# A change to a kernel

A Trainium2 kernel in Tile. Each change is traced through the code before it is run; then its result is given, and at the end why.

## The inputs

From the reference program:

~~~python
D_MODEL = 1024
BATCH = 1
SEQ = 512
DEPTH = 2
GRID_W = 64
CTX_LEN = 256
HEAD_DIM = 64
BRANCH_W = 256
N_BRANCH = 4
A_Q_HEADS = 4
A_KV_HEADS = 2
D_Q_HEADS = 4
D_KV_HEADS = 2
FNET_GROUPS = 4
SGU_GROUPS = 4
GROUP_W = 64
CHUNK = 128
Q_BLOCK = 128
WINDOW = 128
ROPE_BASE = 10000.0
EPS = 1e-6
KV_W = 128
IN_SIZES = (BRANCH_W, KV_W, KV_W, BRANCH_W,
            BRANCH_W, KV_W, KV_W, BRANCH_W,
            BRANCH_W, BRANCH_W,
            BRANCH_W, BRANCH_W, BRANCH_W)
IN_W = 9 * BRANCH_W + 4 * KV_W
kernel_name = "hybrid_prefix_dit_block"
_drawn_inputs = setup_inputs
def setup_inputs(seed: int = 0) -> dict:
    key = jax.random.key(seed)
    ks = jax.random.split(key, 24)
    f32 = jnp.float32
    nrm = lambda k, shape, s: jax.random.normal(k, shape, f32) * s
    return {
        'x': nrm(ks[0], (BATCH, SEQ, D_MODEL), 1.0),
        'c': nrm(ks[1], (BATCH, D_MODEL), 1.0),
        'ctx': nrm(ks[2], (BATCH, CTX_LEN, D_MODEL), 1.0),
        'c_ctx': nrm(ks[3], (D_MODEL,), 1.0),
        'norm_w': 1.0 + nrm(ks[4], (DEPTH, D_MODEL), 0.02),
        'w_ada': nrm(ks[5], (DEPTH, D_MODEL, 3 * D_MODEL), 0.5 * D_MODEL ** -0.5),
        'b_ada': nrm(ks[6], (DEPTH, 3 * D_MODEL), 0.02),
        'w_in': nrm(ks[7], (DEPTH, D_MODEL, IN_W), D_MODEL ** -0.5),
        'qn_a': 1.0 + nrm(ks[8], (DEPTH, HEAD_DIM), 0.02),
        'kn_a': 1.0 + nrm(ks[9], (DEPTH, HEAD_DIM), 0.02),
        'qn_d': 1.0 + nrm(ks[10], (DEPTH, HEAD_DIM), 0.02),
        'kn_d': 1.0 + nrm(ks[11], (DEPTH, HEAD_DIM), 0.02),
        'sink_d': nrm(ks[12], (DEPTH, D_Q_HEADS), 0.5),
        'w_fnet': nrm(ks[13], (DEPTH, FNET_GROUPS, GROUP_W, GROUP_W), GROUP_W ** -0.5),
        'w_sp': nrm(ks[14], (DEPTH, SGU_GROUPS, CHUNK, CHUNK), CHUNK ** -0.5),
        'b_sp': 1.0 + nrm(ks[15], (DEPTH, SGU_GROUPS, CHUNK), 0.02),
        'w_br': nrm(ks[16], (DEPTH, N_BRANCH, BRANCH_W, D_MODEL), BRANCH_W ** -0.5),
        'w_merge': nrm(ks[17], (DEPTH, D_MODEL, N_BRANCH * D_MODEL), D_MODEL ** -0.5),
        'b_merge': nrm(ks[18], (DEPTH, N_BRANCH * D_MODEL), 0.02),
        'w_out': nrm(ks[19], (DEPTH, D_MODEL, D_MODEL), D_MODEL ** -0.5),
    }
def setup_inputs(seed=0):
    import zlib
    import numpy as np
    out = dict(_drawn_inputs(seed))
    spreads = {}
    factors = {'ctx': 5.779,
     'norm_w': 8.0,
     'b_ada': 3.632,
     'qn_a': 8.0,
     'kn_a': 8.0,
     'qn_d': 8.0,
     'kn_d': 8.0,
     'sink_d': 8.0,
     'b_sp': 8.0,
     'b_merge': 8.0}
    for name, (base, spread) in spreads.items():
        noise = np.random.default_rng([zlib.crc32(name.encode()), seed]).standard_normal(out[name].shape)
        drawn = base * np.exp(spread * noise) if base else spread * noise
        out[name] = jnp.asarray(drawn.astype(out[name].dtype))
    for name, factor in factors.items():
        out[name] = (out[name] * factor).astype(out[name].dtype)
    return out
~~~

## The kernel

This version passes the check below. Parts that the changes do not touch are left out, as marked.

~~~python
import numpy as np
import concourse.bass as bass
from concourse import mybir
dt = mybir.dt
F32 = dt.float32
F32R = dt.float32r
BF16 = dt.bfloat16
AF = mybir.ActivationFunctionType
ALU = mybir.AluOpType
AX = mybir.AxisListType
P = 128
D = 1024
KT = 8
NL = 512
# ... lines 15 to 24 stand in the diff
(B_K1, B_K2, B_QA1, B_QA2, B_V0, B_V1, B_QD1, B_QD2, B_AZ, B_DZ, B_CV0, B_CV1,
 B_CU, B_CZ, B_BF, B_BZ) = (0, 1, 2, 3, 4, 5, 6, 7, 8, 10, 12, 13, 14, 16, 18, 20)
NBLK = 22
R_A, R_D, R_B, R_C = 0, 1, 2, 3
S_BADA, S_NORM, S_BM, S_QK, S_SINK, S_N = 0, 24, 32, 64, 70, 74
C_ID, C_BONE, C_N = (0, 128, 256)
def hybrid_trunk(tc, xt, cv, crow, win, wst, wkv, wm, wo, wada, wadat, sm, bsp, wsp, wfn, kc, krope, kmask,
                 kdft, dfl, dfc, out):
    nc = tc.nc
    V = nc.vector
    A = nc.scalar
    G = nc.gpsimd
    T = nc.tensor
    from contextlib import ExitStack
    with ExitStack() as es:
        def pool(name, bufs, space=bass.MemoryType.SB):
            return es.enter_context(tc.tile_pool(name=name, bufs=bufs, space=space))
        pc = pool("const", 1)
        pools = {"h": pool("h", 16), "k": pool("k", 10), "m": pool("m", 2), "z": pool("z", 4),
                 "yb": pool("yb", 8), "sc": pool("sc", 3), "p": pool("p", 3)}
        pq = pool("q", 4)
        pw = pool("w", 3)
# ... lines 47 to 52 left out
        def tl(tag, name, dtype=F32):
            return pools[tag].tile([P, NT], dtype, name=name, tag=tag)
        def quad(name):
            return pools["m"].tile([P, 4, NT], F32, name=name, tag="m")
        def bank(name, tag="mm"):
            return psum[tag].tile([P, 512], F32, name=name, tag=tag)
# ... lines 59 to 61 left out
        def run(g):
            for _ in g:
                pass
# ... lines 65 to 67 left out
        for kk in range(KT):
# ... lines 69 to 71 left out
            xin.append(xq[:, kk % 4])
        k = pc.tile([P, C_N], F32, name="kconst")
        nc.sync.dma_start(k, kc)
        smts, mods = [], []
        for l in range(DEPTH):
            smts.append(pc.tile([P, S_N], F32, name=f"sm{l}"))
            mods.append(pc.tile([P, 24, 2], F32, name=f"mod{l}"))
        nc.sync.dma_start(smts[0], sm[0])
        ident = k[:, C_ID:C_ID + P]
        bone = k[:, C_BONE:C_BONE + P]
        cth = pc.tile([P, KT, 2], F32, name="cth")
        A.activation(cth, craw, AF.Tanh, scale=0.5)
        V.tensor_scalar(cth, cth, 0.5, 0.5, op0=ALU.mult, op1=ALU.add)
        cpad = tl("k", "cpad")[:, :KT * 32].rearrange("p (k c) -> p k c", c=32)
# ... lines 86 to 138 stand in the diff
                T.matmul(d, wh, xh[:, c0:c1], start=first and op, stop=False)
                T.matmul(d, wh, xl[:, c0:c1], start=False, stop=False)
            for d, c0, c1, op, cl in dsts:
                T.matmul(d, wl, xh[:, c0:c1], start=False, stop=last and cl)
        def mmp(dsts, wh, wl, xs, k0, total):
            for d, c0, c1, op, cl in dsts:
                for i, (xh, xl) in enumerate(xs):
                    q = slice(i * P, (i + 1) * P)
                    mm3([(d, c0, c1, op, cl)], wh[:, q], wl[:, q], xh, xl, k0 + i == 0, k0 + i == total - 1)
                    yield 1.27 * (c1 - c0)
        def split(full, cs, name, tag):
            hi, lo = tl(tag, name + "h", F32R), tl(tag, name + "l", F32R)
            A.copy(hi[:, cs], full[:, cs])
            G.tensor_sub(lo[:, cs], full[:, cs], hi[:, cs].bitcast(F32))
            return hi, lo
        def rsqrt(y, v, t, cs):
            A.activation(y[:, cs], v[:, cs], AF.Abs_reciprocal_sqrt)
            A.activation(t[:, cs], y[:, cs], AF.Square)
            V.scalar_tensor_tensor(out=t[:, cs], in0=t[:, cs], scalar=-0.5, in1=v[:, cs],
                                   op0=ALU.mult, op1=ALU.mult)
# ... lines 159 to 167 left out
        def ada_tile(j):
            acc = bank(f"ada{j}", "t")
            for k0 in (0, 4):
                w = pq.tile([P, 4, 256], F32, name=f"aw{j}_{k0}", tag="q")
                nc.sync.dma_start(w, wada[j, :, k0:k0 + 4])
                for i in range(4):
                    c = 32 * i
                    T.matmul(acc[c:c + 32, :256], cpad[:, k0 + i, :], w[:, i],
                             start=(k0 == 0), stop=(k0 == 4), tile_position=(0, c))
            yield
            asb = tl("sc", f"asb{j}")
            A.copy(asb[:, :256], acc[:, :256])
            tp = bank(f"atp{j}", "t")
            for i in range(2):
                T.transpose(tp[:, i * P:(i + 1) * P], asb[:, i * P:(i + 1) * P], ident)
            red = small(f"ared{j}", 4).rearrange("p (i v) -> p i v", v=2)
            V.tensor_reduce(out=red, in_=tp[:, :2 * P].rearrange("p (i g c) -> p i c g", g=4, c=32)[:, :, 0:2, :],
                            op=ALU.add, axis=AX.X)
            V.tensor_tensor(out=mods[0][:, j:j + 9:8, :], in0=red,
                            in1=smts[0][:, S_BADA + j:S_BADA + j + 9:8].unsqueeze(2).to_broadcast([P, 2, 2]),
                            op=ALU.add)
            mk_a(0, slice(j, j + 1))
            yield
# ... lines 191 to 209 stand in the diff
                    macc[l] = pc.tile([P, 24, 2, 2], F32, name=f"macc{l}", tag="macc")
# ... lines 211 to 227 stand in the diff
        class Norm:
            def __init__(self, l, name, cs, tag):
                self.l, self.name, self.cs, self.tag = l, name, cs, tag
            def tiles(self):
                if self.tag == "m":
                    q = quad(f"nq{self.name}")
                    return [q[:, i] for i in range(4)]
                return [tl(self.tag, f"nq{i}{self.name}") for i in range(4)]
            def square(self, kk, x, on_pe=False):
                cs = self.cs
                if on_pe:
                    if kk == 0:
                        self.tiles_()
                    s = tl("yb", f"sq{self.name}{kk}")
                    A.activation(s[:, cs], x[:, cs], AF.Square)
# ... lines 243 to 257 left out
            def tiles_(self):
                acc, self.v, self.t, self.r = self.tiles()
                c0, c1 = self.cs.start, self.cs.stop
# ... lines 261 to 270 left out
            def rstd(self):
# ... lines 272 to 277 left out
                for q in self.parts:
                    rsqrt(self.r, self.v, self.t, q)
            def apply(self, kk, x, hi, lo):
                cs = self.cs
                t = tl("sc", f"hx{self.name}{kk}")
                for v, q0, q1 in ((0, max(cs.start, NC), cs.stop), (1, max(cs.start, 0), min(cs.stop, NC))):
                    if q0 < q1:
                        q, sh = slice(q0, q1), mods[self.l][:, kk, v:v + 1]
                        V.scalar_tensor_tensor(out=t[:, q], in0=x[:, q], scalar=amuls[self.l][:, kk, v:v + 1],
                                               in1=self.r[:, q], op0=ALU.mult, op1=ALU.mult)
                        A.activation(hi[:, q], t[:, q], AF.Identity, bias=sh)
                        V.scalar_tensor_tensor(out=lo[:, q], in0=t[:, q], scalar=sh, in1=hi[:, q].bitcast(F32),
                                               op0=ALU.add, op1=ALU.subtract)
        def htiles(l):
            return ([tl("h", f"hh{l}_{kk}", F32R) for kk in range(KT)],
                    [tl("h", f"hl{l}_{kk}", F32R) for kk in range(KT)])
        ALLC, LATC = slice(0, NT), slice(NC, NT)
        n0 = Norm(0, "0", ALLC, "k")
        for kk in range(KT):
# ... lines 297 to 304 stand in the diff
        wraws = []
        def wst_load(kk):
            wraws.append(tl("z", f"ws{kk}"))
            nc.sync.dma_start(wraws[kk][:, :512], wst[kk])
        run(ada_tile(0))
        for kk in range(KT):
            wst_load(kk)
            n0.apply(kk, xin[kk], hh[kk], hl[kk])
            if kk + 1 < KT:
                ada = ada_tile(kk + 1)
                next(ada)
                if kk:
                    run(ada)
            wh, wl = tl("yb", f"wsh{kk}", F32R), tl("yb", f"wsl{kk}", F32R)
            A.copy(wh[:, :512], wraws[kk][:, :512])
            G.tensor_sub(wl[:, :512], wraws[kk][:, :512], wh[:, :512].bitcast(F32))
            if kk == 0:
                lat4 = [bank(f"st{b}", "mm" if b < 3 else "o") for b in range(4)]
                ctx4 = pps.tile([P, 1024], F32, name="stc", tag="s")
            for b in range(4):
                ws = slice(b * P, (b + 1) * P)
                mm3([(lat4[b], NC, NT, True, True),
                     (ctx4[:, b * NC:(b + 1) * NC], 0, NC, b % 2 == 0, b % 2 == 1)],
# ... lines 328 to 334 stand in the diff
        nc.scalar.dma_start(mraw[:, :2 * P], kmask)
        V.tensor_copy(kb[:, P:], mraw[:, :2 * P])
        for l in range(DEPTH):
            last = l == DEPTH - 1
            WC = LATC if last else ALLC
            QT = [2, 3, 4, 5] + ([] if last else [0, 1])
            segs = [(NC, NT)] + ([] if last else [(0, NC)])
            smt, mod = smts[l], mods[l]
            bmh = pc.tile([P, 32], F32, name=f"bmh{l}", tag="bmh")
            V.tensor_scalar(bmh, smt[:, S_BM:S_BM + 32], 0.5, None, op0=ALU.mult)
            nsink = pc.tile([P, 4], F32, name=f"ns{l}")
            V.tensor_scalar(nsink, smt[:, S_SINK:S_SINK + 4], -1.0, None, op0=ALU.mult)
            def proj(name, cols=None):
                cols = cols or segs
                dst = [(bank(f"p{c0}_{name}{l}")[:, :c1 - c0], c0, c1, True, True) for c0, c1 in cols]
                for k0 in (0, 4):
                    wh, wl = wnext()
                    yield from mmp(dst, wh, wl, list(zip(hh, hl))[k0:k0 + 4], k0, KT)
                return [d[:3] for d in dst]
            def vproj(name, toks, sink):
                accs = [bank(f"v_{name}{l}_{i}", "o" if name == "v" and i == 0 else "mm") for i in toks[::2]]
                for pc_i in range(4):
                    wh, wl = wnext()
                    for i in range(2):
                        kk = pc_i * 2 + i
                        wv_h = wh[:, i * 256:(i + 1) * 256]
                        wv_l = wl[:, i * 256:(i + 1) * 256]
                        for j, t in enumerate(toks):
                            ts_ = slice(t * P, (t + 1) * P)
                            dst = accs[j // 2][:, (j % 2) * 256:(j % 2) * 256 + 256]
                            T.matmul(dst, hh[kk][:, ts_], wv_h, start=(kk == 0 and j % 2 == 0),
                                     stop=False)
                            T.matmul(dst, hh[kk][:, ts_], wv_l, start=False, stop=False)
                            T.matmul(dst, hl[kk][:, ts_], wv_h, start=False,
                                     stop=(kk == KT - 1 and j % 2 == 1))
                            if j % 2:
# ... lines 371 to 376 stand in the diff
                    if pairs:
                        self.s, self.t = (pq.tile([P, 2, NT], F32, name=f"st{i}{name}", tag="q") for i in range(2))
                    else:
                        q = quad(f"st{name}")
                        self.s, self.t = q[:, 0:2], q[:, 2:4]
                def take(self, i, parts):
                    for pst, q0, q1 in parts:
                        A.activation(self.s[:, i, q0:q1], pst, AF.Square)
                        V.tensor_scalar(self.t[:, i, q0:q1], pst, smt[:, self.col + i:self.col + i + 1], None,
                                        op0=ALU.mult)
                def finish(self):
                    cs, name = self.cs, self.name
                    s, t = self.s, self.t
# ... lines 390 to 395 stand in the diff
                    v = s[:, 1]
                    for q0 in range(cs.start, cs.stop, 512):
                        q1 = min(cs.stop, q0 + 512)
                        ss = bank(f"ss{name}{q0}", "t")
                        T.matmul(ss[:, :q1 - q0], bone, s[:, 0, q0:q1], start=True, stop=True)
                        V.tensor_scalar(v[:, q0:q1], ss[:, :q1 - q0], 1.0 / 64, EPS,
                                        op0=ALU.mult, op1=ALU.add)
# ... lines 403 to 405 left out
                    V.tensor_mul(t[:, :, cs], t[:, :, cs], both(r[:, cs]))
                    G.tensor_mul(s[:, 1, L], t[:, 1, L], sin)
                    V.tensor_mul(s[:, 0, L], t[:, 0, L], sin)
                    V.tensor_mul(t[:, :, L], t[:, :, L], both(cos))
                    V.tensor_add(t[:, 1, L], t[:, 1, L], s[:, 0, L])
                    V.tensor_sub(t[:, 0, L], t[:, 0, L], s[:, 1, L])
                    y = pools["m"].tile([P, 4, NT], F32R, name=f"y{name}", tag="m")
                    for i in (1, 0):
                        A.copy(y[:, i, cs], t[:, i, cs])
# ... lines 415 to 424 left out
            def stack_k(res, y, cs, br, name):
                for kv in range(2):
                    pair = []
                    src = 64 * br + 32 * kv
# ... lines 429 to 492 left out
            def transp(p, kts, tagn):
                pt = tl("p", f"pt{tagn}")
                for g0 in range(0, len(kts), 3):
                    g1 = min(len(kts), g0 + 3)
# ... lines 497 to 504 left out
            def attention(br, pace):
                QS = Q[br]
                units = [(kv, q, hd) for kv in range(2) for q in QT for hd in range(2)]
                nxt = scores(br, *units[0], QS)
                yield pace
                pts, f, o = [], None, None
                for i, (kv, q, hd) in enumerate(units):
                    cur = nxt
                    if i + 1 < len(units):
                        nxt = scores(br, *units[i + 1], QS)
# ... lines 515 to 519 left out
                    if q == 2:
                        f = tl("sc", f"yf{br}{kv}{l}")
                    if q in (0, 2):
                        o = bank(f"o{br}{kv}{q}{l}", "o")
                    kts = cur[1]
                    qi = (q - 2) % 6 % 4 if q >= 2 else q
                    dst = o[:, qi * P:(qi + 1) * P]
                    for j, kt_ in enumerate(kts):
                        for hx in range(2):
                            c0 = br * P + kv * 64
                            T.matmul(dst[64 * hx:64 * hx + 64, :], vt[kt_ // 3][:, kt_ % 3, c0:c0 + 64],
                                     pts[hx][:, j * P:(j + 1) * P], start=(j == 0),
                                     stop=(j == len(kts) - 1), tile_position=(0, 64 * hx))
                    pts = []
                    if q in (1, 5):
                        yield ("need", f"z{br}")
                        q0, q1 = (NC, NT) if q == 5 else (0, NC)
                        gate_out(f, o[:, :q1 - q0], Z[br][kv], q0, q1)
                    if q == QT[-1]:
# ... lines 539 to 553 stand in the diff
                        wh, wl = wnext()
                        yield from mmp(gd, wh, wl, list(zip(hh, hl))[k0:k0 + 4], k0, KT)
                    wh, wl = wnext()
                    yield from mmp(yd, wh, wl, yb, 0, 2)
                    g = tl("sc", f"g{l}{r}{j}")
                    if first:
                        if j % 4 == 0:
                            mq = quad(f"M{l}{j}")
                        M[j] = mq[:, j % 4]
                    dst = M[j] if first else g
                    for (gp, q0, q1, _, _), (yp, _, _, _, _) in reversed(list(zip(gd, yd))):
                        A.activation(g[:, q0:q1], gp, AF.Tanh, scale=0.5,
                                     bias=bmh[:, r * 8 + j:r * 8 + j + 1])
# ... lines 567 to 582 stand in the diff
                vt = [None, None]
            def vtiles():
                for i in range(2):
                    vt[i] = tl("k", f"vt{l}_{i}").rearrange("p (a b) -> p a b", b=256)
            def vsink(t, ap):
                A.copy(vt[t // 3][:, t % 3, :], ap)
            def qblock(br):
                rp = Rope(S_QK + 2 * br, WC, f"q{br}{l}", pairs=br == 0)
                for i in range(2):
                    p = yield from proj(f"q{br}{i}")
                    rp.take(i, p)
                RQ[br] = rp
            def zblock(br):
                yield from zproj(f"{br}", Z[br])
            U = []
            def uproj():
                u = pq.tile([P, 2, NT], F32, name=f"u{l}", tag="q")
                U.append(u)
# ... lines 601 to 635 left out
            def bproj():
# ... lines 637 to 641 left out
                fb = pq.tile([P, 2, NT], F32, name=f"fb{l}", tag="q")
# ... lines 643 to 650 left out
                a0, b0 = NC, NC + 256
# ... lines 652 to 661 left out
            def fnet():
# ... lines 663 to 675 left out
                fb = [tl("z", f"yf3{kk}{l}") for kk in range(2)]
                for tab, n, q0, mid0 in ((dfl, NL, NC, NC + 384), (dfc, NC, 0, P)):
                    if last and not q0:
                        continue
                    ys = []
                    for t in range(n // 256):
                        yp = bank(f"yp{l}{q0}{t}", "t")
                        for i in range(4):
                            half, kk = i // 2, i % 2
                            c0 = q0 + t * 256 + half * P
# ... lines 686 to 709 left out
                    for kk in range(2):
# ... lines 711 to 717 left out
                        parts = [(ev[:, 1:P], ac[:, cuts[-2]:cuts[-1]], st)]
# ... lines 719 to 729 left out
            flags = set()
# ... lines 731 to 738 left out
            def drive(main, filler):
                bal = 0
                for x in main:
                    if isinstance(x, tuple):
                        while x[1] not in flags:
                            assert next(filler) is not None
                        continue
                    bal += x
                    while bal > 0:
                        c = next(filler, None)
                        if c is None:
                            break
                        bal -= c
            def paced(g, x):
                for c in g:
                    yield x * c
            def mix(main, side, whole=True, every=1):
                for i, x in enumerate(main):
                    yield x
                    if i % every == 0:
                        next(side, None)
                if whole:
                    run(side)
            if l == 0:
                rk = Rope(S_QK + 4, ALLC, "k0")
                rq = Rope(S_QK, ALLC, "q00", pairs=True)
                for b in range(4):
                    (rk, rq)[b // 2].take(b % 2, [(lat4[b], NC, NT), (ctx4[:, b * NC:(b + 1) * NC], 0, NC)])
                vtiles()
                RQ = {0: rq}
# ... lines 769 to 774 stand in the diff
                while ("u" if l else "v") not in flags:
                    yield
                for br in range(2):
                    yield from stack_k(KS[br], *yk, br, f"{br}{l}")
                if l:
# ... lines 780 to 785 stand in the diff
            if l == 0:
                pre = [("v", lambda: mix(vproj("v", list(range(6)), vsink), sa, False))]
            else:
                pre = [("q0", lambda: mix(qblock(0), sa, False))]
            if l == 0:
                pre += [("stk", lambda: mix(uproj(), sa)), ("gmlp", gmlp)]
            else:
                pre += [("u", lambda: mix(uproj(), sa, False, 2)), ("stk", lambda: mix(gmlp(), sa, True, 1))]
# ... lines 794 to 800 stand in the diff
                yield ("need", "stk")
                yield from attention(0, pace)
                flags.add("a0")
                yield ("need", "z0")
                yield from attention(1, pace)
                flags.add("a1")
            drive(att(), filler)
            run(filler)
            if not last:
                adas = [(0, j) for j in range(16, 24)] + [(1, j) for j in range(24)]
# ... lines 811 to 820 stand in the diff
                e0, e1 = cols[0][0], cols[-1][1]
                xr = tl("sc", f"xr{l}{i}{e0}")
                nc.scalar.dma_start(xr[:, e0:e1], x2d[:, i, e0 - NC:e1 - NC] if last else xt[:, i, e0:e1])
                xn = use or xr
                def fin(acc, c0, c1):
                    for v, q0, q1 in ((1, c0, min(c1, NC)), (0, max(c0, NC), c1)):
                        if q0 < q1:
                            V.scalar_tensor_tensor(out=xn[:, q0:q1], in0=acc[:, q0 - c0:q1 - c0],
                                                   scalar=mod[:, 16 + i, v:v + 1], in1=xr[:, q0:q1],
                                                   op0=ALU.mult, op1=ALU.add)
                    if last:
                        nc.sync.dma_start(out[:, i, c0 - NC:c1 - NC], xn[:, c0:c1])
                if last and i == KT - 1:
                    ws = [wnext(), wnext()]
                    for a_ in accs:
                        for kk in range(KT):
                            w, q = ws[kk // 4], kk % 4
                            mm3([a_], w[0][:, q * P:(q + 1) * P], w[1][:, q * P:(q + 1) * P],
                                MH[kk], ML[kk], kk == 0, kk == KT - 1)
                        fin(*a_[:3])
                    return
                for k0 in (0, 4):
                    wh, wl = wnext()
                    yield from mmp(accs, wh, wl, list(zip(MH, ML))[k0:k0 + 4], k0, KT)
                for a_ in accs:
                    fin(*a_[:3])
            if last:
                for i in range(KT):
                    run(outp(i, [(NC, 512), (512, NT)] if i == KT - 1 else [(NC, NT)]))
# ... lines 850 to 856 stand in the diff
            for i in range(KT):
                drive(paced(outp(i, [c_a, c_b] if i < WHOLE else [c_a], xn[i]), SIDE), side)
                na.square(i, xn[i])
                if i < WHOLE:
                    spill(i)
            run(side)
            hh, hl = htiles(1)
            def ahead(kk):
                na.apply(kk, xn[kk], hh[kk], hl[kk])
            for i in range(WHOLE, KT):
                run(outp(i, [c_b], xn[i]))
                if i == WHOLE:
                    na.rstd()
                else:
                    ahead(i - WHOLE - 1)
                spill(i)
            l, last, smt = 1, True, smts[1]
            vtn = [tl("k", f"vt1_{i}").rearrange("p (a b) -> p a b", b=256) for i in range(2)]
            ka = [bank(f"ka{i}") for i in range(2)]
            va = [bank("va0"), bank("va1", "o")]
            kvb = pps.tile([P, 1024], F32, name="kvb", tag="s")
            def kv(kk, dk, dv, toks):
                wh, wl = wnext()
# ... lines 880 to 915 left out
def _shape_constants():
# ... lines 917 to 924 left out
    krope = np.concatenate([np.tile(np.cos(ang), (4, 1)), np.tile(np.sin(ang), (4, 1))], 1).astype(f)
# ... lines 926 to 931 left out
    th = 2 * np.pi * ((c[:, None] * c[None, :]) % 64) / 64
    kdft = np.concatenate([np.kron(np.eye(2), np.cos(th)), np.kron(np.eye(2), np.sin(th))], 1).astype(f)
    m = np.arange(P)
    def cos(n, e):
        return np.cos(2 * np.pi * ((m[:, None] * e[None, :]) % n) / n) / np.sqrt(n * 64.0)
    def sin(n, e):
# ... lines 938 to 944 left out
def _layouts(x, c, ctx, c_ctx, norm_w, w_ada, b_ada, w_in, qn_a, kn_a, qn_d, kn_d, sink_d,
             w_fnet, w_sp, b_sp, w_br, w_merge, b_merge, w_out):
    f = np.float32
    L = DEPTH
    xall = np.concatenate([ctx[0], x[0]], 0)
    xt = xall.T.reshape(KT, P, NT).transpose(1, 0, 2)
    crow = np.stack([c[0], c_ctx], 0)
# ... lines 952 to 968 left out
    win = np.empty((L, NBLK, P, 1024), f)
# ... lines 970 to 973 left out
    wkv = w_in[1][:, np.concatenate([cols[B_K1], cols[B_K2], av + r, dv + r])].reshape(KT, P, 512)
# ... lines 975 to 979 left out
    wm = np.concatenate([g, y], 4).reshape(L, 4, KT, P, 1280)
    wo = w_out.reshape(L, KT, P, KT, P).transpose(0, 3, 2, 1, 4).reshape(L, KT, P, 1024)
# ... lines 982 to 996 left out
    for kk in range(2):
        for h in range(2):
            wfn[:, kk, 64 * h:64 * h + 64, 64 * h:64 * h + 64] = w_fnet[:, 2 * kk + h]
    kc, krope, kmask, kdft, dfl, dfc = _shape_constants()
# ... lines 1001 to 1004 left out
def kernel(**inputs):
# ... lines 1006 to 1011 left out
    for name in _ORDER:
        a = np.ascontiguousarray(arrs[name])
        arrays[f"in_{name}_dram"] = a
        args.append(nc.dram_tensor(f"in_{name}_dram", a.shape, mybir.dt.from_np(a.dtype),
                                   kind="ExternalInput").ap())
    args.append(nc.dram_tensor("out_0_dram", (P, KT, NL), F32, kind="ExternalOutput").ap())
# ... lines 1018 to 1022 left out
~~~

## The check

Each version is built for the chip and then run in the instruction-level simulator with its race detector on. The run must end, and the outputs must be finite and agree with the reference within bounds. A version can fail by a data race, a semaphore race, a deadlock, NaN or inf, wrong values, a read of memory that it has not written, or a refusal by the build. The simulator fills memory that was never written with NaN and refuses most reads of bytes that still belong to an earlier tile. Tile gives a tile its slot at its first write; tiles of one tag take their slots in the order in which the code first writes them, while other ready work may be reordered; a deadlock over slots is found when the kernel is built.

## Change 1, to the kernel above

~~~diff
--- before.py
+++ after.py
@@ -15,10 +15,10 @@
 NC = 256
 NT = NL + NC
 DEPTH = 2
-PACE = (4500, 4000)
+PACE = (3250, 3250)
 STK = 1000
 WHOLE = 4
-LOADS, W_RAW, W_HI, W_LO = 5, 3, 3, 3
+LOADS, W_RAW, W_HI, W_LO = 5, 6, 3, 3
 SIDE = 0.42
 EPS = 1e-6
 NEG = -1.0e30
@@ -86,53 +86,104 @@
         V.memset(cpad, 0.0)
         V.tensor_mul(cpad[:, :, 0:2], cth, craw)
         x2d = pd.tile([P, KT, NL], F32, name="x2d")
+        TAB = []
         STQ = nc.sync
         cnt = [0]
+        loads, raws, items = [], {}, []
+        def load(src, n):
+            loads.append((src, n))
+            return len(loads) - 1
+        def item(k, n, prep=None, get=None, on_v=None):
+            items.append((k + 1, n, prep, get or (lambda: raws[k][:, :n]), on_v))
+        def pieces(ps):
+            for src, n in ps:
+                item(load(src, n), n)
         def blocks(l, *bs):
-            return [(win[l, b, :, h * 512:h * 512 + 512], 512) for b in bs for h in range(2)]
+            pieces([(win[l, b, :, h * 512:h * 512 + 512], 512) for b in bs for h in range(2)])
         def merged(l, r):
-            return [(wm[l, r, j, :, c0:c0 + n], n) for j in range(KT) for c0, n in ((0, 512), (512, 512), (1024, 256))]
+            pieces([(wm[l, r, j, :, c0:c0 + n], n) for j in range(KT) for c0, n in ((0, 512), (512, 512), (1024, 256))])
+        def merged_s(l, r):
+            def parts(j):
+                return [(wm[l, r, j, :, :512], 512), (wm[l, r, j, :, 512:1024], 512)]
+            def four(j):
+                (a, b), (c, d) = parts(j), parts(j + 4)
+                return [a, b, c, d]
+            ids = [[load(*x) for x in four(0)]]
+            ys = []
+            for j in range(4):
+                more = four(j + 1) if j < 3 else []
+                y0 = load(wm[l, r, j, :, 1024:], 256)
+                nxt = [load(*x) for x in more[:1]]
+                y1 = load(wm[l, r, j + 4, :, 1024:], 256)
+                nxt += [load(*x) for x in more[1:]]
+                ids.append(nxt)
+                ys.append((y0, y1))
+            for j in range(4):
+                a11, a12, a21, a22 = ids[j]
+                s1 = []
+                def prep(a11=a11, a12=a12, a21=a21, a22=a22, s1=s1):
+                    t = tl("p", f"s1_{a11}")[:, :512]
+                    V.tensor_add(t, raws[a21], raws[a22])
+                    G.tensor_sub(raws[a21], raws[a11], raws[a21])
+                    V.tensor_sub(raws[a11], t, raws[a11])
+                    G.tensor_sub(raws[a12], raws[a12], raws[a11])
+                    s1.append(t)
+                item(a11, 512, on_v=False)
+                item(a12, 512, on_v=True)
+                item(a22, 512, prep, lambda k=a11: raws[k], on_v=False)
+                item(a22, 512, None, lambda k=a21: raws[k], on_v=l == 1)
+                item(a22, 512, None, lambda s1=s1: s1[0], on_v=False)
+                item(ys[j][0], 256, on_v=False)
+                item(a22, 512, None, lambda k=a12: raws[k], on_v=True)
+                item(a22, 512, on_v=False)
+                item(ys[j][1], 256, on_v=False)
         def outw(l, j0=0):
-            return [(wo[l, j, :, h * 512:h * 512 + 512], 512) for j in range(j0, KT) for h in range(2)]
-        plan, both = [], [0, 0]
+            pieces([(wo[l, j, :, h * 512:h * 512 + 512], 512) for j in range(j0, KT) for h in range(2)])
+        both = [0, 0]
         for l in range(DEPTH):
             if l == 0:
-                plan += blocks(l, B_V0, B_V1)
+                blocks(l, B_V0, B_V1)
             else:
-                plan += 2 * [(wkv[kk], 512) for kk in range(KT)]
-                both[1] = len(plan)
-                plan += blocks(l, B_QA1, B_QA2)
-            plan += blocks(l, B_CU, B_CU + 1, B_CV0, B_CV1, B_CZ, B_CZ + 1, B_QD1, B_QD2, B_AZ, B_AZ + 1)
-            plan += merged(l, R_C) + blocks(l, B_DZ, B_DZ + 1, B_BF, B_BF + 1, B_BZ, B_BZ + 1)
+                pieces(2 * [(wkv[kk], 512) for kk in range(KT)])
+                both[1] = len(items)
+                blocks(l, B_QA1, B_QA2)
+            blocks(l, B_CU, B_CU + 1, B_CV0, B_CV1, B_CZ, B_CZ + 1, B_QD1, B_QD2, B_AZ, B_AZ + 1)
+            merged(l, R_C)
+            blocks(l, B_DZ, B_DZ + 1, B_BF, B_BF + 1, B_BZ, B_BZ + 1)
             for r in (R_A, R_D, R_B):
-                plan += merged(l, r)
-            plan += outw(l)
+                merged_s(l, r)
+            outw(l)
             if l == 0:
-                both[0] = len(plan)
-                plan += outw(l, WHOLE)
-        loaded, ready = [], []
+                both[0] = len(items)
+                outw(l, WHOLE)
+        ready, prepped = [], [0]
         def wload(upto):
-            while len(loaded) < min(upto, len(plan)):
-                i = len(loaded)
-                src, n = plan[i]
-                raw = pw.tile([P, 512], F32, name=f"wr{i}", tag="wraw", bufs=W_RAW)
-                nc.sync.dma_start(raw[:, :n], src)
-                loaded.append(raw)
+            for k in range(len(raws), min(upto, len(loads))):
+                src, n = loads[k]
+                raws[k] = pw.tile([P, 512], F32, name=f"wr{k}", tag="wraw", bufs=W_RAW)
+                nc.sync.dma_start(raws[k][:, :n], src)
         def wround(upto):
-            while len(ready) < min(upto, len(plan)):
+            while len(ready) < min(upto, len(items)):
                 i = len(ready)
-                n, raw = plan[i][1], loaded[i]
+                _, n, _, get, on_v = items[i]
+                raw = get()
                 hi = pw.tile([P, 512], F32R, name=f"wh{i}", tag="whi", bufs=W_HI)
                 lo = pw.tile([P, 512], F32R, name=f"wl{i}", tag="wlo", bufs=W_LO)
-                A.copy(hi[:, :n], raw[:, :n])
-                on_v = i % 3 == 0 if both[0] <= i < both[1] else i % 3 == 2 and i >= 24
-                (V if on_v else G).tensor_sub(lo[:, :n], raw[:, :n], hi[:, :n].bitcast(F32))
+                A.copy(hi[:, :n], raw)
+                if on_v is None:
+                    on_v = i % 3 == 0 if both[0] <= i < both[1] else i % 3 == 2 and i >= 24
+                (V if on_v else G).tensor_sub(lo[:, :n], raw, hi[:, :n].bitcast(F32))
                 ready.append((hi, lo))
         def wnext():
             i = cnt[0]
             cnt[0] += 1
-            wload(i + LOADS)
+            wload(max(k for k, *_ in items[i:i + LOADS]))
             wround(i + 2)
+            while prepped[0] < min(i + 3, len(items)):
+                prep = items[prepped[0]][2]
+                if prep:
+                    prep()
+                prepped[0] += 1
             return ready[i]
         def mm3(dsts, wh, wl, xh, xl, first, last):
             for d, c0, c1, op, cl in dsts:
@@ -191,19 +242,15 @@
         def ada_rest(names):
             cb = []
             for v in range(2):
-                for half in range(2):
-                    t = tl("z", f"cb{v}{half}")
-                    nc.scalar.dma_start(t[:, :512], crow[v:v + 1, half * 512:half * 512 + 512].to_broadcast([P, 512]))
-                    cb.append(t)
+                t = pq.tile([P, 2, NT], F32, name=f"cb{v}", tag="q").rearrange("p a b -> p (a b)")
+                nc.scalar.dma_start(t[:, :D], crow[v:v + 1, :].to_broadcast([P, D]))
+                cb += [t[:, :512], t[:, 512:D]]
             yield 3000
-            for v in range(2):
-                for half in range(2):
-                    t = cb[2 * v + half]
-                    th = tl("sc", f"cbt{v}{half}")
-                    A.activation(th[:, :512], t[:, :512], AF.Tanh, scale=0.5)
-                    V.scalar_tensor_tensor(out=t[:, :512], in0=th[:, :512], scalar=1.0, in1=t[:, :512],
-                                           op0=ALU.add, op1=ALU.mult)
-                    yield 1000
+            for i, t in enumerate(cb):
+                th = tl("sc", f"cbt{i}")
+                A.activation(th[:, :512], t, AF.Tanh, scale=0.5)
+                V.scalar_tensor_tensor(out=t, in0=th[:, :512], scalar=1.0, in1=t, op0=ALU.add, op1=ALU.mult)
+                yield 1000
             macc = {}
             for l, j in names:
                 if l not in macc:
@@ -211,17 +258,18 @@
                 for half in range(2):
                     w = tl("p", f"at{l}_{j}_{half}")
                     nc.sync.dma_start(w[:, :512], wadat[l, j, :, half * 512:half * 512 + 512])
-                    for v in range(2):
+                    for v in range(1 if l and j >= 16 else 2):
                         junk = tl("sc", f"aj{l}_{j}_{half}{v}")
                         V.tensor_tensor_reduce(
-                            out=junk[:, :512], in0=w[:, :512], in1=cb[2 * v + half][:, :512], scale=0.5,
+                            out=junk[:, :512], in0=w[:, :512], in1=cb[2 * v + half], scale=0.5,
                             scalar=0.0, op0=ALU.mult, op1=ALU.add, accum_out=macc[l][:, j, v, half:half + 1])
                     yield 1000
                 if j in (7, 15, 23):
                     s = slice(j - 7, j + 1)
-                    V.tensor_add(mods[l][:, s, :], macc[l][:, s, :, 0], macc[l][:, s, :, 1])
-                    V.tensor_tensor(out=mods[l][:, s, :], in0=mods[l][:, s, :],
-                                    in1=smts[l][:, S_BADA + j - 7:S_BADA + j + 1].unsqueeze(2).to_broadcast([P, 8, 2]),
+                    nv = 1 if l and j == 23 else 2
+                    V.tensor_add(mods[l][:, s, :nv], macc[l][:, s, :nv, 0], macc[l][:, s, :nv, 1])
+                    V.tensor_tensor(out=mods[l][:, s, :nv], in0=mods[l][:, s, :nv],
+                                    in1=smts[l][:, S_BADA + j - 7:S_BADA + j + 1].unsqueeze(2).to_broadcast([P, 8, nv]),
                                     op=ALU.add)
                 if j == 15:
                     mk_a(l, slice(0, 8))
@@ -297,8 +345,6 @@
             n0.square(kk, xin[kk], on_pe=True)
         n0.rstd()
         kb = pc.tile([P, 3 * P], BF16, name="kbf")
-        rt_ = pc.tile([P, 2 * NL], F32, name="krope")
-        cos, sin = rt_[:, :NL], rt_[:, NL:]
         identb, mprev, mnext = kb[:, :P], kb[:, P:2 * P], kb[:, 2 * P:]
         hh, hl = htiles(0)
         lat4, ctx4 = [], None
@@ -328,7 +374,6 @@
                     wh[:, ws], wl[:, ws], hh[kk], hl[kk], kk == 0, kk == KT - 1)
             if kk == 0:
                 run(ada)
-        nc.sync.dma_start(rt_, krope)
         nc.sync.dma_start(smts[1], sm[1])
         V.tensor_copy(kb[:, :P], ident)
         mraw = tl("sc", "mraw")
@@ -371,6 +416,13 @@
                                 yield 650
                 for j, t in enumerate(toks):
                     sink(t, accs[j // 2][:, (j % 2) * 256:(j % 2) * 256 + 256])
+            def tables(name):
+                if not TAB:
+                    for i in range(2):
+                        t = tl("z", f"rt{i}{name}")
+                        nc.scalar.dma_start(t[:, :NL], krope[:, i * NL:(i + 1) * NL])
+                        TAB.append(t[:, :NL])
+                return TAB
             class Rope:
                 def __init__(self, col, cs, name, pairs=False):
                     self.col, self.cs, self.name = col, cs, name
@@ -390,6 +442,7 @@
                     L = LATC
                     def both(ap):
                         return ap.unsqueeze(1).to_broadcast([P, 2, ap.shape[-1]])
+                    cos, sin = tables(name)
                     V.tensor_add(s[:, 0, cs], s[:, 0, cs], s[:, 1, cs])
                     yield
                     r = tl("sc", f"r{name}")
@@ -539,15 +592,14 @@
                         YB[br].append(split(f, WC, f"yb{br}{kv}{l}", "yb"))
             M = [None] * KT
             MH, ML = [None] * KT, [None] * KT
-            def merge(r, first=False, final=False, ctag="mm"):
+            def merge(r, first=False):
                 yb = YB[r]
-                mlp = mq = None
                 for j in range(KT):
                     g_l = bank(f"gl{l}{r}{j}")
                     y_l = bank(f"yl{l}{r}{j}")
                     gd, yd = [(g_l, NC, NT, True, True)], [(y_l, NC, NT, True, True)]
                     if not last:
-                        gyc = bank(f"gc{l}{r}{j}", ctag)
+                        gyc = bank(f"gc{l}{r}{j}")
                         gd.append((gyc[:, :NC], 0, NC, True, False))
                         yd.append((gyc[:, NC:], 0, NC, False, True))
                     for k0 in (0, 4):
@@ -567,16 +619,93 @@
                         V.scalar_tensor_tensor(out=dst[:, q0:q1], in0=g[:, q0:q1], scalar=1.0, in1=yp,
                                                op0=ALU.add, op1=ALU.mult)
                     if not first:
-                        (V if final else G).tensor_add(M[j][:, WC], M[j][:, WC], g[:, WC])
+                        G.tensor_add(M[j][:, WC], M[j][:, WC], g[:, WC])
+            HN = (WC.stop - WC.start) // 2
+            H1, H2 = slice(WC.start, WC.start + HN), slice(WC.start + HN, WC.stop)
+            BO = {}
+            def combos():
+                t23 = [[[tl("k", f"T{n}{part}{i}{l}", F32R) for i in range(2)] for part in "hl"] for n in (2, 3)]
+                t4 = [pq.tile([P, 2, NT], F32R, name=f"T4{part}{l}", tag="q") for part in "hl"]
+                def at(ts, kk):
+                    return [t[kk // 2][:, (kk % 2) * HN:(kk % 2) * HN + HN] for t in ts]
+                for n in (11, 21, 22, 1, 2, 3, 4):
+                    BO[n] = []
+                for kk in range(4):
+                    fa, fb = tl("sc", f"fa{l}{kk}"), tl("p", f"fb{l}{kk}")
+                    for f, k_ in ((fa, kk), (fb, kk + 4)):
+                        (V if f is fa else G).tensor_add(f[:, WC], hh[k_][:, WC].bitcast(F32), hl[k_][:, WC].bitcast(F32))
+                    V.tensor_sub(fa[:, H1], fa[:, H2], fa[:, H1])
+                    V.tensor_sub(fa[:, H2], fb[:, H2], fa[:, H2])
+                    V.tensor_sub(fb[:, H2], fb[:, H2], fa[:, H1])
+                    V.tensor_sub(fb[:, H1], fb[:, H1], fb[:, H2])
+                    one = [hh[kk][:, H2], hl[kk][:, H2]]
+                    two, three = at(t23[0], kk), at(t23[1], kk)
+                    four = [t[:, kk // 2, (kk % 2) * HN:(kk % 2) * HN + HN] for t in t4]
+                    for n, (hi, lo), src in ((2, two, fb[:, H2]), (3, three, fa[:, H2]), (1, one, fa[:, H1]),
+                                             (4, four, fb[:, H1])):
+                        A.copy(hi, src)
+                        (G if n < 3 else V).tensor_sub(lo, src, hi.bitcast(F32))
+                        BO[n].append((hi, lo))
+                    BO[11].append((hh[kk][:, H1], hl[kk][:, H1]))
+                    BO[21].append((hh[kk + 4][:, H1], hl[kk + 4][:, H1]))
+                    BO[22].append((hh[kk + 4][:, H2], hl[kk + 4][:, H2]))
+                    yield
+            def block(dst, n, start):
+                wh, wl = wnext()
+                for i, (xh, xl) in enumerate(BO[n]):
+                    q = slice(i * P, (i + 1) * P)
+                    T.matmul(dst, wh[:, q], xh, start=start and i == 0, stop=False, skip_group_check=True)
+                    T.matmul(dst, wh[:, q], xl, start=False, stop=False, skip_group_check=True)
+                    T.matmul(dst, wl[:, q], xh, start=False, stop=i == 3, skip_group_check=True)
+                    yield 1.27 * HN
+            def branch(r, j, tags):
+                y_l = bank(f"yl{l}{r}{j}", tags[0])
+                yd = [(y_l, NC, NT, True, True)]
+                if not last:
+                    yd.append((bank(f"yc{l}{r}{j}", tags[1])[:, :NC], 0, NC, True, True))
+                wh, wl = wnext()
+                yield from mmp(yd, wh, wl, YB[r], 0, 2)
+                return yd
+            def merge_s(r, final=False):
+                for j in range(4):
+                    z, x, y = (bank(f"{n}{l}{r}{j}")[:, :HN] for n in "zxy")
+                    g0, g1 = (tl("sc", f"g{l}{r}{i}") for i in (j, j + 4))
+                    bias = [bmh[:, r * 8 + i:r * 8 + i + 1] for i in (j, j + 4)]
+                    def gate(i, jj, g, yd):
+                        for yp, q0, q1, _, _ in reversed(yd):
+                            V.scalar_tensor_tensor(out=g[:, q0:q1], in0=g[:, q0:q1], scalar=1.0, in1=yp,
+                                                   op0=ALU.add, op1=ALU.mult)
+                        (V if final else G).tensor_add(M[jj][:, WC], M[jj][:, WC], g[:, WC])
+                    yield from block(z, 11, True)
+                    A.copy(g0[:, H1], z)
+                    yield from block(x, 21, True)
+                    V.tensor_add(g0[:, H1], x, g0[:, H1])
+                    A.activation(g0[:, H1], g0[:, H1], AF.Tanh, scale=0.5, bias=bias[0])
+                    yield from block(z, 2, False)
+                    A.copy(g1[:, H1], z)
+                    yield from block(y, 3, True)
+                    yield from block(z, 1, False)
+                    A.copy(g1[:, H2], z)
+                    V.tensor_add(g1[:, H2], y, g1[:, H2])
+                    yd = yield from branch(r, j, ("o", "t"))
+                    yield from block(z, 22, False)
+                    A.activation(g0[:, H2], z, AF.Tanh, scale=0.5, bias=bias[0])
+                    gate(0, j, g0, yd)
+                    yield from block(y, 4, False)
+                    V.tensor_add(g1[:, H1], y, g1[:, H1])
+                    A.activation(g1[:, WC], g1[:, WC], AF.Tanh, scale=0.5, bias=bias[1])
+                    yd = yield from branch(r, j + 4, ("t", "o"))
+                    gate(1, j + 4, g1, yd)
                     if final:
-                        hi = tl("k", f"MH{l}{j}", F32R)
-                        if j % 2 == 0:
-                            mlp = pq.tile([P, 2, NT], F32R, name=f"ML{l}{j}", tag="q")
-                        lo = mlp[:, j % 2, :]
-                        A.activation(hi[:, WC], M[j][:, WC], AF.Copy, scale=0.5)
-                        V.scalar_tensor_tensor(out=lo[:, WC], in0=M[j][:, WC], scalar=0.5,
-                                               in1=hi[:, WC].bitcast(F32), op0=ALU.mult, op1=ALU.subtract)
-                        MH[j], ML[j] = hi, lo
+                        if j:
+                            lq = pq.tile([P, 2, NT], F32R, name=f"ML{l}{j}", tag="q")
+                        for i, jj in enumerate((j, j + 4)):
+                            hi = tl(("yb", "k", "p", "k")[j], f"MH{l}{jj}", F32R)
+                            lo = lq[:, i, :] if j else tl("yb", f"ML{l}{jj}", F32R)
+                            A.activation(hi[:, WC], M[jj][:, WC], AF.Copy, scale=0.5)
+                            V.scalar_tensor_tensor(out=lo[:, WC], in0=M[jj][:, WC], scalar=0.5,
+                                                   in1=hi[:, WC].bitcast(F32), op0=ALU.mult, op1=ALU.subtract)
+                            MH[jj], ML[jj] = hi, lo
             KS, Q = {0: [], 1: []}, {0: [], 1: []}
             Z, YB = {r: [] for r in range(4)}, {r: [] for r in range(4)}
             if l == 0:
@@ -769,6 +898,7 @@
             else:
                 rk, RQ = NEXT, {}
             def stacks_a():
+                TAB.clear()
                 yk = yield from rk.finish()
                 if l == 0:
                     yq = yield from RQ[0].finish()
@@ -780,6 +910,7 @@
                     yq = yield from RQ[0].finish()
                 yield from stack_q(Q[0], *yq, f"0{l}")
             def stacks_d():
+                TAB.clear()
                 yq = yield from RQ[1].finish()
                 yield from stack_q(Q[1], *yq, f"1{l}")
             sa, sd = stacks_a(), stacks_d()
@@ -794,7 +925,7 @@
             filler = seq(pre + [
                 ("q1", lambda: qblock(1)), ("z0", lambda: mix(zblock(0), sd)),
                 ("mc", lambda: merge(R_C, first=True)), ("z1", lambda: zblock(1)),
-                ("b", bproj), ("ma", ("a0", lambda: merge(R_A))),
+                ("b", bproj),
             ])
             pace = PACE[l]
             def att():
@@ -811,10 +942,11 @@
                 side = seq([("fnet", fnet), ("ada", lambda: ada_rest(adas))])
             else:
                 side = seq([("fnet", fnet)])
-            drive(paced(merge(R_D, ctag="o"), SIDE), side)
-            while "fnet" not in flags:
-                next(side)
-            drive(paced(merge(R_B, final=True, ctag="o"), SIDE), side)
+            run(combos())
+            for r in (R_A, R_D, R_B):
+                while r == R_B and "fnet" not in flags:
+                    next(side)
+                drive(paced(merge_s(r, final=r == R_B), SIDE), side)
             def outp(i, cols, use=None):
                 accs = [(bank(f"ow{l}{i}{c0}", "mm" if c1 - c0 > 256 else "t")[:, :c1 - c0], c0, c1, True, True)
                         for c0, c1 in cols]
@@ -850,7 +982,7 @@
                 continue
             c_a, c_b = (0, 512), (512, NT)
             na, nb = Norm(1, "1a", slice(*c_a), "m"), Norm(1, "1b", slice(*c_b), "m")
-            xn = [tl("yb", f"xn{i}") for i in range(KT)]
+            xn = [tl("yb" if i < 4 else "z", f"xn{i}") for i in range(KT)]
             def spill(i):
                 nb.square(i, xn[i])
                 nc.scalar.dma_start(x2d[:, i, :], xn[i][:, NC:])
~~~

### Trace

1. Hunks in order.
 - PACE changes; W_RAW goes 3 to 6 (tag "wraw", 2 KiB per slot).
 - The weight plan becomes `loads`/`raws`/`items`; `merged_s` adds seven-product weight combinations written in place in raws, plus an `s1_` tile in tag "p".
 - `ada_rest` puts `cb` in tag "q" as two tiles, and skips v=1 for l=1, j>=16.
 - The `krope` constant goes; `tables` loads it into tag "z".
 - `merge` loses its final form; `combos`, `block`, `branch` and `merge_s` arrive (tags "k", "q", "sc", "p"; banks "mm", "o", "t").
 - MH/ML move to "yb", "k", "p", "q".
 - `TAB.clear()`; R_A leaves the filler; the merge loop is new; xn[4..7] move to "z".

2. Algebra. Let A11, A12 be the k-halves of output j, A21, A22 those of j+4, and Bxy the halves of h. `prep` gives t = A21+A22 = S1, raws[a21] = A11-A21 = S3, raws[a11] = S1-A11 = S2, raws[a12] = A12-S2 = S4. `combos` gives fa[H1] = B12-B11 = T1, fa[H2] = B22-B12 = T3, fb[H2] = B22-T1 = T2, fb[H1] = B21-T2 = -T4.
 In `merge_s`, z = A11B11 is copied to g0[H1], and x = A12B21 completes C11. z += S2T2 goes to g1[H1]; y = S3T3; z += S1T1 goes to g1[H2], plus y: C22. z += S4B22 is C12. y += A22(-T4), added to g1[H1], is C21. All four are the right products, and the item order 11, 21, 2, 3, 1, y0, 22, 4, y1 equals the `wnext` order.

3. Are originals rounded before `prep` overwrites them? The prep at item x runs in the call i = x-2, after `wround(i + 2)` has rounded up to x-1. Items x-2 (a11) and x-1 (a12) are therefore rounded. Raws up to a22 are loaded, because `items[i:i+5]` contains x. G reads raws[a11] before V overwrites it; Tile orders that pair. Closed.

4. Raw slots, six: a11, a12, a21, a22, y0 and n11 fill them; y1, n12, n21 and n22 take slots in that order as holders are released: a11 (third item), a21 (fourth), y0 (sixth), a12 (seventh). The seventh and eighth items need no later load than a22, and the ninth needs y1, which precedes n12. The last group has no successor of its own kind, so the output pieces follow. No cycle.

5. PSUM. z, x, y take the three "mm" uses of one trip. HN is 384 in layer 0 and 256 in layer 1, so each fits one 2 KiB bank. Only the first block of each has start=True; the Trainium skill's PSUM page says that a matmul without first_mm adds where the bit is set, and those columns were set by that first block. Reads of z between blocks are ordered by Tile. Each VectorE op takes one PSUM input; the G ops take SBUF only.

6. Overwritten hh. `one` writes hh[kk][:, H2] after fa was summed from it; B12 alone is no operand of a product. BO[11], BO[21], BO[22] read untouched halves. The projection blocks and `bproj` are emitted before `run(combos())`.

7. Slots in "yb" (8). YB[A] and YB[D] fill it once C is gone; `need z1` puts merge C ahead of the D split. The B split may wait for A's merge to end, which does not need B. MH0, MH4, ML0, ML4 then sit beside YB[B]; xn[0..3] follow. The "k" tag has T2/T3 in 8 of 10 and MH later. In "p", MH2 and MH6 leave one slot for `s1_` of j=3 or an `at` tile, each freed by its own readers.

8. Slots in "q" (4): does ML hang with T4 (2) and cb (2)? T4 frees at j=3, so ML1 and ML2 fit; ML3 needs a cb slot, hence the end of `ada_rest`. If much of that remained for `outp`, xr tiles could fill the three "sc" slots ahead of junk, a cycle. Count: one j costs 7 x 4 x 1.27 x 384 + 2 x 2 x 1.27 x 768 = 17556; four give 70225; times 0.42 and three branches about 88.5k. The ada side costs 3000 + 4000 + 64 x 1000 = 71k. That leaves about 17k for fnet, and a spill of some 6k more is still harmless, since xr2 first appears after two outp calls of about 3.3k each. The fnet yields are left out; its printed loops are small (three tiles of four matmuls, and folded tables). Likely closed, not certain.

9. Unwritten bytes. macc[1] v=1 for j>=16 is never written; `nv` is 1 at j=23, and it has one reader, `mod[:, 16 + i, v]`. In layer 1 the columns start at NC, so the v=1 range is (256, 256), empty. For j=7 and 15 both values are written. Closed.

10. Tables. `tables(name)` writes both z tiles before `cos, sin` are read. TAB is cleared at the start of each stack generator, and "stk" runs sa to its end before sd starts. The four xn "z" tiles of layer 0 are finished before layer 1's tables. The "z" users in left-out lines stay unseen.

11. Space. Wide tags: h 49152, k 30720, m 24576, z 12288, yb 24576, sc 9216, p 9216, q 24576, w 12 x 2048 = 24576; total 208896 bytes. Printed constants: 1024 + 592 + 384 + 384 + 768 + 64 + 128 + 32 = 3376, and two left-out small ones near 200. About 212.4k against the skill's approximate 208 KiB = 212992. The growth is 6144 - 4096 = 2048 bytes. The remaining small pools are left out, so the total cannot be completed; this is a real risk, though the move of krope offsets most of it.

12. Weighing. No printed line gives a race, wrong value or unwritten read. The riskiest new accesses are the in-place raws, closed by `wround(i + 2)` before `prep`, and the ML3 slot, closed by the pacing count. The residual risks are the space total and the unseen fnet cost. The forecast is a pass.

Verdict before the run: it passes the check (chance of passing: 77 in 100).

### Result

The version passed the check. It also gave the right result on a Trainium2 chip.

## Why change 1 passed

A near version deadlocked:

~~~text
DeadlockException: Deadlock detected!
Tile bmh1_8238 (needed by I-8239, InstTensorScalarPtr from kernel.py::393) is waiting for a slot of tag 'bmh' of pool 'const' (bufs=1); all of that tag's slots are held by bmh0_675.
Tile yb300h_4620 (needed by I-4622, InstTensorCopy from kernel.py::202) is waiting for a slot of tag 'yb' of pool 'yb' (bufs=8); all of that tag's slots are held by yb000h_2235, yb000l_2236, yb010h_2898, yb010l_2899, yb100h_3769, yb100l_3770, yb110h_4284, yb110l_4285.
Tile cb10_4632 (needed by I-4633, InstDMACopy from kernel.py::247) is waiting for a slot of tag 'z' of pool 'z' (bufs=4); all of that tag's slots are held by cb00_4628, cb01_4630, yf300_4413, yf310_4414.
[cut]
~~~

From that version to this one:

~~~diff
--- before.py
+++ after.py
@@ -243,17 +243,13 @@
             cb = []
             for v in range(2):
-                for half in range(2):
-                    t = tl("z", f"cb{v}{half}")
-                    nc.scalar.dma_start(t[:, :512], crow[v:v + 1, half * 512:half * 512 + 512].to_broadcast([P, 512]))
-                    cb.append(t)
+                t = pq.tile([P, 2, NT], F32, name=f"cb{v}", tag="q").rearrange("p a b -> p (a b)")
+                nc.scalar.dma_start(t[:, :D], crow[v:v + 1, :].to_broadcast([P, D]))
+                cb += [t[:, :512], t[:, 512:D]]
             yield 3000
-            for v in range(2):
-                for half in range(2):
-                    t = cb[2 * v + half]
-                    th = tl("sc", f"cbt{v}{half}")
-                    A.activation(th[:, :512], t[:, :512], AF.Tanh, scale=0.5)
-                    V.scalar_tensor_tensor(out=t[:, :512], in0=th[:, :512], scalar=1.0, in1=t[:, :512],
-                                           op0=ALU.add, op1=ALU.mult)
-                    yield 1000
+            for i, t in enumerate(cb):
+                th = tl("sc", f"cbt{i}")
+                A.activation(th[:, :512], t, AF.Tanh, scale=0.5)
+                V.scalar_tensor_tensor(out=t, in0=th[:, :512], scalar=1.0, in1=t, op0=ALU.add, op1=ALU.mult)
+                yield 1000
             macc = {}
             for l, j in names:
@@ -266,5 +262,5 @@
                         junk = tl("sc", f"aj{l}_{j}_{half}{v}")
                         V.tensor_tensor_reduce(
-                            out=junk[:, :512], in0=w[:, :512], in1=cb[2 * v + half][:, :512], scale=0.5,
+                            out=junk[:, :512], in0=w[:, :512], in1=cb[2 * v + half], scale=0.5,
                             scalar=0.0, op0=ALU.mult, op1=ALU.add, accum_out=macc[l][:, j, v, half:half + 1])
                     yield 1000
~~~

The place most likely to break is the tag of the conditioning-row tiles (`crow`) that `ada_rest` loads. The line `t = pq.tile([P, 2, NT], F32, name=f"cb{v}", tag="q")` keeps them out of "z".

In the near version, "z" (four slots) held `yf300`, `yf310`, `cb00` and `cb01`, and `cb10` waited. The yf3 tiles are, by their names, freed by B's splits (the calls are left out), and the first of these, which writes `yb300h`, waited for "yb": all eight slots held YB[A] and YB[D]. `merge_s` for A frees A's four. The message is cut before the last link. Likely it is "sc": `cbt10` needs `cb10`, and later `g` tiles of merge A must be first written after it. So A's merge waits on itself; `bmh1` only waits downstream.

The rule is Tile's: one tag's tiles take slots in code order, and with all slots held the next tile waits until a holder is released. The message shows the waits.

With cb in "q", `cb1` needs no yf3 slot; `yb300h` may wait for merge A, which no longer waits, through cb, for that split. Before the change, cb also stood in "z", but `("a0", lambda: merge(R_A))` ran in the filler ahead of the side work, so A's "yb" slots did not depend on cb. Passing also shows the space total fits.

The trace in hindsight. Steps 7 and 8 decided it: step 7 found the eight "yb" slots and that the B split waits on A, and step 8 put cb in "q". Neither followed the chain cb, yf3, split, merge A that the near version closed.

Step 4 is false where it says "The last group has no successor of its own kind, so the output pieces follow": after A's and D's last group the next `merged_s` loads follow; only after R_B does `outw`. No cycle results. Step 8 is false where it says that ML3's need of a cb slot means "the end of `ada_rest`": `range(1 if l and j >= 16 else 2)` skips v=1 for the last eight j of layer 1, so `cb1` is last read at (1, 15) and its slot frees 16 yields before the end.

Recounted, 17556, 70225, 71k, 208896 and 3376 hold. Steps 8, 10 and 11 rested on left-out lines (fnet's yields, other "z" users, small pools); the pass settles the deadlock and space doubts at build.

To carry over. When a change moves a merge later, or alters the tag of tiles in interleaved side work, follow each waiting slot to the reader that frees its holder, including in-order scratch tags shared by both streams.
